# A change to a kernel

A Trainium2 kernel in raw Bass. Each change is traced through the code before it is run; then its result is given, and at the end why.

## The inputs

From the reference program:

~~~python
D_MODEL = 1024
BATCH = 1
SEQ = 256
DEPTH = 2
N_BRANCH = 4
MIX_W = D_MODEL // N_BRANCH
HEAD_DIM = 64
CONV_A_K = 31
NA_HEADS = MIX_W // HEAD_DIM
NA_ROWS = 8
NA_COLS = 16
GRID_W = 64
DIL_HEADS = MIX_W // HEAD_DIM
DIL_PAIRS = ((128, 1), (512, 4), (2048, 16))
SWA_Q_HEADS = MIX_W // HEAD_DIM
SWA_KV_HEADS = SWA_Q_HEADS // 2
SWA_WINDOW = 128
Q_BLOCK = 128
ROPE_THETA = 500000.0
ROPE_DIMS = HEAD_DIM // 4
D_FF = 2816
FFN_CONV_K = 3
EPS = 1e-6
NEG_INF = -1e30
IN_SIZES = (
    N_BRANCH * D_MODEL,
    2 * MIX_W,
    3 * NA_HEADS * HEAD_DIM,
    3 * DIL_HEADS * HEAD_DIM,
    SWA_Q_HEADS * HEAD_DIM,
    2 * SWA_KV_HEADS * HEAD_DIM,
)
N_IN = sum(IN_SIZES)
IN_SPLITS = [int(s) for s in np.cumsum(IN_SIZES)[:-1]]
CTX_LEN = 256
N_MOD = 9
D_MIX = 1024
F_GROUPS = 4
F_GROUP_DIM = 64
F_W = F_GROUPS * F_GROUP_DIM
CONV_HEADS = 4
CONV_HEAD_DIM = 64
CONV_W = CONV_HEADS * CONV_HEAD_DIM
CONV_K = 3
MLA_HEADS = 8
QK_NOPE = 64
QK_ROPE = 32
V_DIM = 64
OFF_F = 0
def setup_inputs(seed=0):
    out = dict(first_inputs(seed))
    for name, value in second_inputs(seed + 1).items():
        if name != "x":
            out[name + "_2"] = value
    return out
def setup_inputs(seed=0):
    import zlib
    import numpy as np
    out = dict(_drawn_inputs(seed))
    spreads = {}
    factors = {'g_mix': 3.826,
     'gate_b': 8.0,
     'a_conv_b': 5.487,
     'a_ln_g': 4.441,
     'a_ln_b': 8.0,
     'na_qn': 8.0,
     'na_kn': 8.0,
     'na_rpb': 3.624,
     'dil_qn': 8.0,
     'dil_kn': 8.0,
     'swa_qn': 8.0,
     'swa_kn': 8.0,
     'swa_sink': 8.0,
     'g_ffn': 2.687,
     'ffn_conv_b': 5.36,
     'ctx_2': 5.291,
     'ffn1_norm_2': 8.0,
     'mix_norm_2': 7.998,
     'q_norm_2': 64.0,
     'w_uq_2': 2.941,
     'kv_norm_2': 64.0,
     'ffn2_norm_2': 64.0,
     'final_norm_2': 8.162}
    for name, (base, spread) in spreads.items():
        noise = np.random.default_rng([zlib.crc32(name.encode()), seed]).standard_normal(out[name].shape)
        drawn = base * np.exp(spread * noise) if base else spread * noise
        out[name] = __import__('jax').numpy.asarray(drawn.astype(out[name].dtype))
    for name, factor in factors.items():
        out[name] = (out[name] * factor).astype(out[name].dtype)
    return out
~~~

## The kernel

This version passes the check below. Parts that the changes do not touch are left out, as marked.

~~~python
from contextlib import ExitStack
import numpy as np
import concourse.bass as bass
from concourse import mybir
ALU = mybir.AluOpType
ACT = mybir.ActivationFunctionType
F32 = mybir.dt.float32
F32R = mybir.dt.float32r
AX_X = mybir.AxisListType.X
P = 128
DEPTH = 2
D = 1024
DC = D // P
SEQ = 256
EPS = 1e-6
DH = 64
BRANCHES = 4
CONV_K = 31
CONV_PAD = CONV_K // 2
GRID_W = 64
NA_ROWS, NA_COLS = 8, 16
RPB_R, RPB_C = 2 * NA_ROWS - 1, 2 * NA_COLS - 1
FF = 2816
FC = FF // P
FH = FC // 2
N_IN = 6656
OFF_A, OFF_NA, OFF_DIL, OFF_SWQ, OFF_SWKV = 4096, 4608, 5376, 6144, 6400
N_MOD = 9
QL, KVL, KR = 384, 256, 32
MLA_H, NOPE, ROPE, VD = 8, 64, 32, 64
IN2 = 1696
MOD_UNITS = N_MOD * D // 256
# ... lines 33 to 39 stand in the diff
MLA_SCALE = float(NOPE + ROPE) ** -0.5
def table_arrays():
    t = {}
    t["ident"] = np.eye(P)
    t["ones"] = np.ones((P, P))
    t["heads"] = np.kron(np.eye(2), np.ones((DH, DH)))
    t["cond_row"] = np.tile(np.eye(32)[:, 0:2], (4, 1))
    pos = np.arange(SEQ)
    inv = np.float32(500000.0) ** (-np.arange(0, 16, 2, dtype=np.float32) / np.float32(16))
    ang = (pos.astype(np.float32)[:, None] * inv[None, :].astype(np.float32)).astype(np.float32).astype(np.float64)
    cos, sin, rot = np.ones((DH, SEQ)), np.zeros((DH, SEQ)), np.zeros((DH, DH))
    for i in range(8):
        cos[i] = cos[i + 8] = np.cos(ang[:, i])
        sin[i] = sin[i + 8] = np.sin(ang[:, i])
        rot[i + 8, i] = -1.0
        rot[i, i + 8] = 1.0
    t["cos1"], t["sin1"], t["rot1"] = np.tile(cos, (2, 1)), np.tile(sin, (2, 1)), np.kron(np.eye(2), rot)
    q = (np.arange(2)[None, :, None] * P + np.arange(P)[:, None, None])
    k = np.arange(SEQ)[None, None, :]
    d = k - q
    count = (abs(d) <= 64).astype(int) + (d % 4 == 0) + (d % 16 == 0)
    t["dil_count"] = count.reshape(P, -1)
    t["dil_bias"] = np.where(count > 0, 0.0, NEG).reshape(P, -1)
    t["swa_bias"] = np.where(abs(d) <= 128, 0.0, NEG).reshape(P, -1)
    w = np.arange(P)[:, None] % GRID_W
# ... lines 65 to 101 left out
def plan_stream(A):
# ... lines 103 to 106 left out
    mod = [Phase(f"2.{l}.mod", MOD_UNITS, (DC, 256), 0, mod_cols(A["w_mod_2"][l]), split=False) for l in range(DEPTH)]
# ... lines 108 to 110 left out
    def gate_up(w, first):
        return [(lambda d, e=e: d[:, :, e * P:(e + 1) * P], cols(w, first + e * FF, P, P)) for e in range(2)]
    for l in range(DEPTH):
        w = A["w_in"][l]
        ph.append(Phase(f"1.{l}.glu", 2, (DC, 256), 2, cols(w, OFF_A, 256, 256)))
        for name, first in (("naq", OFF_NA), ("nak", OFF_NA + 256), ("nav", OFF_NA + 512),
                            ("dilq", OFF_DIL), ("dilk", OFF_DIL + 256), ("dilv", OFF_DIL + 512)):
            ph.append(Phase(f"1.{l}.{name}", 1, (DC, 256), 2, cols(w, first, 256, 256)))
        ph.append(Phase(f"1.{l}.swq", 1, (DC, 256), 2,
                        [(lambda d, e=e: d[:, :, e * DH:(e + 1) * DH], cols(w, OFF_SWQ + h * DH, 0, DH))
                         for e, h in enumerate((0, 2, 1, 3))]))
        ph.append(Phase(f"1.{l}.swkv", 1, (DC, 256), 3, cols(w, OFF_SWKV, 256, 256)))
        ph.append(Phase(f"1.{l}.gates", 16, (DC, 256), 2, cols(w, 0, 256, 256)))
        wb = A["w_branch"][l].rearrange("n (c p) d -> n p c d", p=P)
        ph.append(Phase(f"1.{l}.branch", BRANCHES, (2, D), DC, lambda j, wb=wb: wb[j]))
        ph.append(Phase(f"1.{l}.out", 4, (DC, 256), 2, cols(A["w_out"][l], 0, 256, 256)))
        ph.append(Phase(f"1.{l}.up", FC, (DC, 256), 2, gate_up(A["w_up"][l], 0)))
        for h in range(2):
            dn = A["w_down"][l][h * FH * P:(h + 1) * FH * P, :]
            ph.append(Phase(f"1.{l}.down{h}", DC, (FH, P), 1, cols(dn, 0, P, P)))
    for l in range(DEPTH):
        def ffn(name, w_in, w_out):
            for h in range(2):
                ph.append(Phase(f"{name}.up{h}", FH, (DC, 256), 2, gate_up(w_in, h * FH * P)))
                ph.append(Phase(f"{name}.down{h}", DC, (FH, P), 1, cols(w_out[h * FH * P:(h + 1) * FH * P, :], 0, P, P)))
        ffn(f"2.{l}.ffn1", A["ffn1_w_in_2"][l], A["ffn1_w_out_2"][l])
        w = A["w_in_2"][l]
        ph.append(Phase(f"2.{l}.in", 4, (DC, 256), 2, cols(w, 0, 256, 256)))
        for name, first, width, tiles in (("q01", 1024, 256, 2), ("q2", 1280, 128, 1), ("kv", 1408, 256, 2)):
            ph.append(Phase(f"2.{l}.{name}", 1, (DC, width), tiles, cols(w, first, width, width)))
        ph.append(Phase(f"2.{l}.kr", 1, (DC, P), 1,
                        [(lambda d, e=e: d[:, :, e * KR:(e + 1) * KR], cols(w, 1664, 0, KR)) for e in range(4)]))
        uq = A["w_uq_2"][l].rearrange("(c p) (h d) -> p c h d", p=P, d=NOPE + ROPE)
        ph.append(Phase(f"2.{l}.uq", 2, (QL // P, 384), 3, [
# ... lines 145 to 148 left out
        ph.append(Phase(f"2.{l}.ukv", 1, (KVL // P, D), 8, [
            (lambda d, c=c, a=a: d[:, c, 512 * a:512 * a + 512].rearrange("p (h d) -> p h d", h=MLA_H),
             lambda j, c=c, a=a, ukv=ukv: ukv[:, c, :, NOPE * a:NOPE * a + NOPE])
            for c in range(KVL // P) for a in range(2)]))
        ph.append(Phase(f"2.{l}.out", 4, (DC, 256), 2, cols(A["w_out_2"][l], 0, 256, 256)))
        ffn(f"2.{l}.ffn2", A["ffn2_w_in_2"][l], A["ffn2_w_out_2"][l])
    order, at_s, t = [], 0, 0
    given = mod_order()
    for p in ph:
        p.s0, p.t0 = at_s, t
        at_s += p.n
        t += p.n * p.tiles
        for j in range(p.n):
            p.mods[j] = given.get((p.name, j), [])
            order.append((p, j))
            order += [(mod[l], u) for l, u in p.mods[j]]
    for p in ph + mod:
        p.g, p.landed = [None] * p.n, [None] * p.n
    reached = [0] * RAW
    for g, (p, j) in enumerate(order):
        reached[g % RAW] += 16 * p.loads
        p.g[j], p.landed[j] = g, reached[g % RAW]
    for p, q in zip(ph, ph[1:]):
        p.after = q
    ph[-1].after = None
    return ph, mod, order
# ... lines 175 to 195 stand in the diff
            + [("head", k, 4 + k) for k in range(12)] + [("head", 12, None), ("head", 13, None)])
def steps(eng, n, head=0):
    reps = (n - 1 - head) // 4
    if reps < 2:
        for j in range(n):
            yield j, None
        return
    for j in range(head):
        yield j, None
    with eng.Fori(0, reps) as i:
        for u in range(4):
            yield head + u, i
    for j in range(head + 4 * reps, n):
        yield j, None
def at(base, j, i, k=1):
    return base + k * j if i is None else i * (4 * k) + (base + k * j)
def build(nc, A, out, tables, where):
    phases, mod_phases, order = plan_stream(A)
    by_name = {p.name: p for p in phases}
    rows, column = [], {}
    def param(key, ap):
        column[key] = sum(r.shape[0] for r in rows)
        rows.append(ap)
    def vec(x):
        return x.rearrange("(c p) -> c p", p=P)
    for l in range(DEPTH):
# ... lines 222 to 228 left out
        for k in ("na_qn", "na_kn", "dil_qn", "dil_kn", "swa_qn", "swa_kn"):
            v = A[k][l].rearrange("(a d) -> a d", a=1)
            column[(k, l)] = sum(r.shape[0] for r in rows)
            rows.append(v)
# ... lines 233 to 238 left out
    n_rows = sum(r.shape[0] for r in rows)
# ... lines 240 to 242 left out
    for r in rows:
        done, n = 0, r.shape[0]
        while done < n:
# ... lines 246 to 249 left out
            else:
                pieces.append((b, p0, take, 0, P, r[done:done + take, :]))
            done += take
        r0 += n
    with ExitStack() as ctx:
# ... lines 255 to 283 left out
        def tab(tile, names, name):
            first = where[names[0]][0]
            a, n = where[name]
            return tile[:, a - first:a - first + n]
# ... lines 288 to 291 left out
        with ExitStack() as s1:
# ... lines 293 to 295 left out
            with ExitStack() as s:
                q = sb_in(s)
                t1 = q("t1", [P, sum(where[k][1] for k in BLOCK1)])
                gates = q("gates", [P, BRANCHES * DC, SEQ])
# ... lines 300 to 318 left out
        with ExitStack() as s2:
# ... lines 320 to 329 left out
            with ExitStack() as s:
                q = sb_in(s)
                t2 = q("t2", [P, sum(where[k][1] for k in BLOCK2)])
# ... lines 333 to 352 left out
        sp_ = [psum(f"scores{i}", [P, 512]) for i in range(2)]
# ... lines 354 to 362 left out
        def pcol_at(key, off, j, i):
            if i is None:
# ... lines 365 to 382 left out
        s_root = sem("s_root")
# ... lines 384 to 390 left out
        s_sc = sem("s_sc")
# ... lines 392 to 402 left out
        s_rpbm = sem("s_rpbm")
# ... lines 404 to 406 left out
        s_conv = sem("s_conv")
# ... lines 408 to 424 left out
        s_cond = sem("s_cond")
        s_modmm = sem("s_modmm")
        s_modrow = sem("s_modrow")
        s_modt = sem("s_modt")
        s_modout = sem("s_modout")
# ... lines 430 to 470 left out
        def norm_conv(l):
            return dict(chunks=[[(y1[:, c, :], 0, SEQ)] for c in range(2)], width=SEQ, mat=ones, scale=1.0 / 256,
                        jobs=[(y1[:, c, :], 0, SEQ, pcol(("a_ln_g", l), c), None, y1[:, c, :], None) for c in range(2)])
# ... lines 474 to 476 left out
        def jobs_block1(l):
            out_ = []
            for br in range(3):
                for h in range(4):
# ... lines 481 to 486 left out
                    out_.append(dict(
# ... lines 488 to 494 left out
            return out_
        def jobs_block2(last):
            out_ = []
# ... lines 498 to 501 left out
            for h in range(MLA_H):
                r = slice(DH * (h % 2), DH * (h % 2) + DH)
                for t in range(2):
                    out_.append(dict(both=False, rows=r, pr=pr2, prt=prt2, scores=[score(h, P * t, 0, 512)],
# ... lines 506 to 508 left out
            if not last:
                for h in range(MLA_H):
                    r = slice(DH * (h % 2), DH * (h % 2) + DH)
                    out_.append(dict(both=True, rows=r, pr=pr2, prt=prt2,
# ... lines 513 to 516 left out
            return out_
        slots1 = slots_block1()
        row_turns = -(-row_blocks // 4)
        turned_total = 4 + row_turns + 4 + 4
        def rope_done(l, p):
            return 4 * l + p - 1
        def rope2_done(l, k):
            return 4 * DEPTH + 2 * l + k + 1
        def c2_done(l):
            return sum(2 * (1 if m == DEPTH - 1 else 2) for m in range(l + 1))
        plain_total = 8 * DEPTH + DC
        def norm_mod(l, i, nseg):
            return norm_x(nseg, None, h2_hi, h2_lo,
                          bias=lambda c, s: mods[:, l, 3 * i * DC + c, s:s + 1],
                          gain_of=lambda c, s: mod_gs[:, l, i, c, s:s + 1])
        sg_conv = sm[:, :].rearrange("p (c t) -> p c t", c=2)
        def conv_out(k):
            return hf[:, (k - 1) % 2, 0:SEQ]
        def bank_of(ph, j, m, ring=2):
            if ring == 4 and ph.tiles == DC:
                return (acc, sp_)[m // 2 % 2][(ph.t0 + m) % 2]
            return (sp_ if ring == 4 and j % 2 else acc)[(ph.t0 + ph.tiles * j + m) % 2]
        def down_bank(ph, j):
            pairs = (acc, sp_) if ph.name[0] == "1" else (sp_, acc)
            return pairs[j // 2 % 2][(ph.t0 + j) % 2]
# ... lines 542 to 547 stand in the diff
        block = ctx.enter_context(nc.Block())
        @block.sync
        def _(sp):
            def load(ph, j, g, unit):
                dst = raw[:, g % RAW, 0:ph.el]
                dst = dst.rearrange("p (c n) -> p c n", c=ph.shape[0])
                for where_to, src in ph.parts:
                    sp.dma_start(where_to(dst), src(unit)).then_inc(s_raw[g % RAW], 16)
            def slot_free(g):
                if g < RAW:
                    return
                p, j = order[g - RAW]
                if p.split:
                    sp.wait_ge(s_lo, p.s0 + j + 1)
                else:
                    sp.wait_ge(s_modmm, mod_at(p, j) + 1)
            for ph in phases:
                head = ph.n if any(ph.mods.values()) else 0
                if head == 0 and ph.n > 2 * RAW:
                    for p, j in (order[g - RAW] for g in ph.g[0:RAW]):
                        if not p.split:
                            sp.wait_ge(s_modmm, mod_at(p, j) + 1)
                for j, i in steps(sp, ph.n, head):
                    if i is None:
                        slot_free(ph.g[j])
                        load(ph, j, ph.g[j], j)
                        for l, u in ph.mods[j]:
                            mod = mod_phases[l]
                            slot_free(mod.g[u])
                            load(mod, u, mod.g[u], u)
# ... lines 578 to 584 left out
        def _(pool):
# ... lines 586 to 594 left out
            for l in range(DEPTH):
# ... lines 596 to 610 left out
                ph = by_name[f"1.{l}.branch"]
                for j in range(1, BRANCHES):
                    for m in range(0, DC, 4):
# ... lines 614 to 616 left out
                        pool.tensor_tensor(gates[:, m:m + 4, :], gates[:, m:m + 4, :], gates[:, DC * j + m:DC * j + m + 4, :],
# ... lines 618 to 627 left out
        def _(pe):
# ... lines 629 to 637 left out
            def norm(spec):
                if len(spec["chunks"]) == DC:
                    n("sq", sum(len(parts) for parts in spec["chunks"]))
                    pe.wait_ge(s_sum, n("sum", DC))
                    if n("norm"):
                        pe.wait_ge(s_root, n("norm"))
                    if n("mod"):
                        pe.wait_ge(s_modout, n("mod"))
                    pe.matmul(stat[:, 0:spec["width"]], spec["mat"], rstd[:, 0:spec["width"]], start=True, stop=True)\
                      .then_inc(s_total, 1)
                    n("norm", 1)
                    return
                for c, parts in enumerate(spec["chunks"]):
                    k = n("sq", len(parts))
                    pe.wait_ge(s_sq, k)
                    if c == 0 and n("norm"):
                        pe.wait_ge(s_root, n("norm"))
                    pe.matmul(stat[:, 0:spec["width"]], spec["mat"], sq[:, n("sum") % 2, 0:spec["width"]],
                              start=(c == 0), stop=(c == len(spec["chunks"]) - 1)).then_inc(s_sum, 1)
                    n("sum", 1)
                n("norm", 1)
# ... lines 659 to 710 left out
            def scores(a, job):
# ... lines 712 to 714 left out
                bank = sp_[b % 2]
# ... lines 716 to 744 left out
            def mod_unit(l, u):
                k = n("mod", 1) - 1
                g = mod_phases[l].g[u]
                pe.wait_ge(s_raw[g % RAW], mod_phases[l].landed[u])
                if k >= 2:
                    pe.wait_ge(s_modout, k - 1)
                for c in range(DC):
                    r = slice(32 * (c % 4), 32 * (c % 4) + 32)
                    ins = pe.matmul(mod_bank(k)[r, 0:256], cond[:, c, :], raw[:, g % RAW, c * 256:(c + 1) * 256],
                                    start=(c < 4), stop=(c >= 4))
                ins.then_inc(s_modmm, 1)
            def mod_turn():
                k = n("modt", 1) - 1
                pe.wait_ge(s_modrow, k + 1)
                for m in range(2):
                    ins = pe.matmul(mod_bank(k)[:, 256 + 2 * m:258 + 2 * m], mod_row[:, k % 2, m * P:(m + 1) * P],
                                    cond_row, start=True, stop=True)
                ins.then_inc(s_modt, 1)
# ... lines 763 to 766 left out
            norm(norm_x(1, ("g_mix", 0), h1_hi, h1_lo))
# ... lines 768 to 771 left out
            for l in range(DEPTH):
                nm = f"1.{l}."
                if l:
                    norm(norm_x(1, ("g_mix", l), h1_hi, h1_lo))
                for j in range(2):
                    unit(nm + "glu", j, None, h1_hi, h1_lo, SEQ, plain(256), fresh=1 if j == 0 else 0)
                for name in ("naq", "nak", "nav", "dilq", "dilk", "dilv", "swq"):
                    ph = by_name[nm + name]
                    if name in ("nav", "dilv"):
                        pe.wait_ge(s_lo, ph.s0 + 1)
                        for tok in range(2):
                            values(ph.t0 + tok, h1_hi, h1_lo, 0, DC, tok,
                                   lambda w, s, k: w[:, s, k * 256:k * 256 + 256], ph.s0 % 2, 256)
                    else:
                        unit(nm + name, 0, None, h1_hi, h1_lo, SEQ, plain(256))
                ph = by_name[nm + "swkv"]
                pe.wait_ge(s_lo, ph.s0 + 1)
                pe.wait_ge(s_accfree, ph.t0 - 1)
                for k in range(DC):
                    bank, cols = acc[ph.t0 % 2][:, 0:SEQ], slice(k * 256, k * 256 + P)
                    pe.matmul(bank, whi[:, ph.s0 % 2, cols], h1_hi[:, k, :], start=(k == 0), stop=False)
                    pe.matmul(bank, whi[:, ph.s0 % 2, cols], h1_lo[:, k, :], start=False, stop=False)
                    ins = pe.matmul(bank, wlo[:, ph.s0 % 2, cols], h1_hi[:, k, :], start=False, stop=(k == DC - 1))
                ins.then_inc(s_acc, 1)
                for tok in range(2):
                    values(ph.t0 + 1 + tok, h1_hi, h1_lo, 0, DC, tok,
                           lambda w, s, k: w[:, s, k * 256 + P:k * 256 + 256], ph.s0 % 2, P)
                jobs = jobs_block1(l)
                pe.wait_ge(s_tab1, 16 * (l + 1))
                pe.wait_ge(s_rpb, 16 * 16 * (l + 1))
# ... lines 802 to 808 stand in the diff
                        pe.wait_ge(s_conv, 2 * l + 1)
                        pe.wait_ge(s_root, n("norm"))
                        for c in range(2):
                            ins = pe.matmul(stat[:, 0:SEQ], ones, y1[:, c, :], start=(c == 0), stop=(c == 1))
                        ins.then_inc(s_mean, 1)
                    if kind == "var":
                        norm(norm_conv(l))
                    if kind == "head" and k < 12:
                        if k == 0:
                            pe.wait_ge(s_roped, 4 * (l + 1))
                            pe.wait_ge(s_accfree, by_name[nm + "gates"].t0)
                            pe.wait_ge(s_rpbm, 4 * (l + 1))
# ... lines 821 to 840 stand in the diff
                            pe.wait_ge(s_roped, rope_done(l, k) - 1)
                        w = 512 if k < 5 else 256
                        pe.matmul(rotp[:, 0:w], tab(t1, BLOCK1, "rot1"), head_tiles(k), start=True, stop=True).then_inc(s_rot, 1)
# ... lines 844 to 850 stand in the diff
                for j in range(BRANCHES):
                    if j == 0:
                        pe.wait_ge(s_ylo, l + 1)
                        pe.wait_ge(s_olo, n("job"))
                    unit(nm + "branch", j, None, br_hi, br_lo, SEQ,
                         lambda w, s, m, k: w[:, s, k * D + m * P:k * D + m * P + P], c0=2 * j, ring=4)
                pe.wait_ge(s_mixlo, 2 * (l + 1))
                for j in range(4):
                    unit(nm + "out", j, None, h1_hi, h1_lo, SEQ, plain(256))
                norm(norm_x(1, ("g_ffn", l), h1_hi, h1_lo))
                for j, i in steps(pe, FC, 2):
                    unit(nm + "up", j, i, h1_hi, h1_lo, SEQ, plain(256), ring=4, fresh=1 if j == 0 else 0)
                for h in range(2):
                    if l == DEPTH - 1:
                        pe.wait_ge(s_cx, 16)
                        for c in (4 * h, 4 * h + 2):
                            turn([cstage[:, t, (c + e) * P:(c + e + 1) * P] for e in range(2) for t in range(2)])
                    down(nm + f"down{h}", a1_hi, a1_lo, SEQ, h * FH, n("alo", FH) - FH)
            for l in range(DEPTH):
                nm = f"2.{l}."
                last = l == DEPTH - 1
                def ffn(name, nseg, norm_spec):
                    norm(norm_spec)
                    for h in range(2):
                        for j, i in steps(pe, FH, 2):
# ... lines 876 to 879 left out
                norm(norm_mod(l, 1, 2))
# ... lines 881 to 887 left out
                norm(norm_rows(qr, 3, T, ("q_norm_2", l), h2_hi, h2_lo, 4))
                unit(nm + "kr", 0, None, h2_hi, h2_lo, 512, plain(P))
                norm(norm_rows(kvr, 2, 512, ("kv_norm_2", l), h2_hi, h2_lo, 2))
                pe.wait_ge(s_tab2, 16 * (l + 1))
                for seg in range(1 if last else 2):
# ... lines 893 to 897 left out
                    for ch in range(2):
                        if f:
                            pe.wait_ge(s_f1e, 2 * f)
                        for nt in range(2):
                            ins = pe.matmul(sp_[ch][:, nt * 256:(nt + 1) * 256],
# ... lines 903 to 949 left out
                mine = mods_block2(l)
                pe.wait_ge(s_root, n("norm"))
                scores(0, jobs[0])
                for k in range(len(jobs) + 2):
                    if k + 1 < len(jobs):
                        scores(k + 1, jobs[k + 1])
                    if 0 <= k - 1 < len(mine):
                        mod_turn()
                    if k < len(mine):
                        mod_unit(1, mine[k])
# ... lines 960 to 966 left out
            norm(norm_final())
# ... lines 968 to 974 left out
        def _(act):
# ... lines 976 to 980 left out
            def copy(out_, in_, **kw):
                return act.activation(out_, in_, ACT.Copy, **kw)
            def round_next(name, j, i):
                ph = by_name[name]
                to, e = next_unit(ph, j)
                if to is None:
# ... lines 987 to 992 left out
            def mod_rows():
                k = n("mod", 1) - 1
                act.wait_ge(s_modmm, k + 1)
                if k >= 2:
                    act.wait_ge(s_modt, k - 1)
                copy(mod_row[:, k % 2, :], mod_bank(k)[:, 0:256]).then_inc(s_modrow, 1)
# ... lines 999 to 1007 left out
            def squares(spec, ready=()):
                for s_, v in ready:
                    act.wait_ge(s_, v)
                for parts in spec["chunks"]:
                    k = n("sum", 1)
                    if k > 2:
                        act.wait_ge(s_sum, k - 2)
                    for src, lo_, w in parts:
                        act.activation(sq[:, (k - 1) % 2, lo_:lo_ + w], src, ACT.Square).then_inc(s_sq, 1)
            def take_root(spec):
                k = n("norm", 1)
                if len(spec["chunks"]) == DC:
                    act.wait_ge(s_total, n("total", 1))
                else:
                    act.wait_ge(s_sum, n("sum"))
# ... lines 1023 to 1026 left out
                act.activation(root[:, 0:spec["width"]], stat[:, 0:spec["width"]], ACT.Sqrt,
                               bias=eps[:, 0:1], scale=spec["scale"]).then_inc(s_root, 1)
            def round_norm(spec):
                for src, lo_, w, g_, b_, hi, lo in spec["jobs"]:
                    if lo is None:
# ... lines 1032 to 1035 left out
                    if b_ is None:
# ... lines 1037 to 1039 left out
            def norm(spec, ready=()):
                squares(spec, ready)
# ... lines 1042 to 1047 left out
            def exps(a, job, masked):
# ... lines 1049 to 1054 left out
                if job["sink"] is not None:
                    act.activation(esink[:, b % 2, :], npeak[:, b % 2, :], ACT.Exp, bias=job["sink"])
                for t in range(seg):
                    src = sm[:, t * w:(t + 1) * w] if masked else sp_[b % 2][:, t * w:(t + 1) * w]
                    dst = job["pr"][:, b % 2, t * w:(t + 1) * w]
                    kw = dict(bias=npeak[:, b % 2, t:t + 1], scale=1.0 if masked else MLA_SCALE)
                    if job["count"] is None:
# ... lines 1062 to 1081 left out
            squares(norm_x(1, ("g_mix", 0), h1_hi, h1_lo), [(s_turned, 4)])
# ... lines 1083 to 1085 left out
            for l in range(DEPTH):
# ... lines 1087 to 1089 left out
                else:
                    norm(norm_x(1, ("g_mix", l), h1_hi, h1_lo), [(s_accfree, by_name[nm + "glu"].t0)])
                ph = by_name[nm + "glu"]
                round_next(nm + "glu", 0, None)
                act.wait_ge(s_pad1, 2 * (l + 1))
                for m in range(2):
                    tile_out(ph.t0 + m, u1[:, m, CONV_PAD:CONV_PAD + SEQ], SEQ, scale=0.5).then_inc(s_accfree, 1)
                round_next(nm + "glu", 1, None)
                for m in range(2):
                    t = ph.t0 + 2 + m
                    act.wait_ge(s_acc, t + 1)
                    act.activation(y1[:, m, :], acc[t % 2][:, 0:SEQ], ACT.Tanh, scale=0.5).then_inc(s_accfree, 1)
                for q_, name in enumerate(("naq", "nak", "nav", "dilq", "dilk", "dilv", "swq", "swkv")):
                    round_next(nm + name, 0, None)
                    ph = by_name[nm + name]
                    for m in range(ph.tiles):
                        if name in ("nav", "dilv"):
                            dst = v1[:, m, 256 * (q_ // 3):256 * (q_ // 3) + 256]
                        elif name == "swkv" and m >= 1:
                            dst = v1[:, m - 1, 512:640]
                        else:
                            first = {"naq": 0, "nak": 2, "dilq": 4, "dilk": 6, "swq": 8, "swkv": 10}[name]
                            dst = qk[:, first + m, :]
                        tile_out(ph.t0 + m, dst, P if name == "swkv" and m >= 1 else SEQ).then_inc(s_accfree, 1)
                if l == 0:
                    act.wait_ge(s_condzero, 1)
                    act.wait_ge(s_turned, 4 + row_turns)
                    for s, key in enumerate(("c", "c_ctx")):
                        a = column[key]
# ... lines 1119 to 1131 stand in the diff
                        act.activation(sg_conv, y1[:, :, :], ACT.Tanh, scale=0.5).then_inc(s_zt, 1)
                    if gate is not None:
                        round_next(nm + "gates", gate, None)
# ... lines 1135 to 1141 stand in the diff
                            t = ph.t0 + 2 * gate + m
                            act.wait_ge(s_acc, t + 1)
                            act.activation(gates[:, 2 * gate + m, :], acc[t % 2][:, 0:SEQ], ACT.Tanh, scale=0.5,
                                           bias=pcol(("gate_b", l), 2 * gate + m)).then_inc(s_accfree, 1)
                    if kind == "head" and k == 1:
                        act.wait_ge(s_ya, l + 1)
# ... lines 1148 to 1155 stand in the diff
                for c in range(2):
                    act.wait_ge(s_mix, 6 * l + 5 + c)
                    copy(h1_hi[:, 4 * c:4 * c + 4, :], gates[:, 4 * c:4 * c + 4, :], scale=0.5).then_inc(s_mixhi, 1)
                for j in range(4):
                    round_next(nm + "out", j, None)
                norm(norm_x(1, ("g_ffn", l), h1_hi, h1_lo), [(s_accfree, by_name[nm + "up"].t0)])
                ph = by_name[nm + "up"]
                wcol = lambda tap, half, j, i: pcol_at(("ffn_conv_w", l), tap * 2 * FC + half * FC, j, i)
                for j, i in steps(act, FC, 2):
                    round_next(nm + "up", j, i)
                    if j >= 1:
                        act.wait_ge(s_accfree, at(ph.t0, j, i, 2))
                        act.activation(sg1[:, (j - 1) % 2, :], cg[:, (j - 1) % 2, :], ACT.Silu).then_inc(s_silu, 1)
                    if j >= 2:
                        act.wait_ge(s_af, at(FC * l - 1, j, i))
                        dst = a1_hi[:, j - 2, :] if i is None else a1_hi[:, bass.ds(i * 4 + (j - 2), 1), :].rearrange("p a t -> p (a t)")
                        copy(dst, af1[:, j % 2, :]).then_inc(s_ahi, 1)
                    act.wait_ge(s_acc, at(ph.t0 + 2, j, i, 2))
                    for half, dst in enumerate((cg, cu)):
                        act.activation(dst[:, j % 2, :], bank_of(ph, j, half, 4)[:, 0:SEQ], ACT.Identity, scale=wcol(1, half, j, i),
                                       bias=pcol_at(("ffn_conv_b", l), half * FC, j, i)).then_inc(s_cen, 1)
                j = FC
                act.wait_ge(s_accfree, ph.t0 + 2 * FC)
                act.activation(sg1[:, (j - 1) % 2, :], cg[:, (j - 1) % 2, :], ACT.Silu).then_inc(s_silu, 1)
                for j in (FC, FC + 1):
# ... lines 1181 to 1189 left out
            for l in range(DEPTH):
                nm = f"2.{l}."
                last = l == DEPTH - 1
                def ffn(name, nseg, spec, ready):
                    norm(spec, ready)
# ... lines 1195 to 1208 left out
                norm(norm_mod(l, 1, 2), [(s_accfree, by_name[nm + "in"].t0)])
# ... lines 1210 to 1227 left out
                for name, dst, w in (("q01", lambda m: qr[:, m, 0:T], T), ("q2", lambda m: qr[:, 2, 0:T], T),
# ... lines 1229 to 1231 left out
                    if name == "kv":
                        squares(q_norm, [(s_accfree, ph.t0)])
                    if name == "kr":
                        squares(kv_norm, [(s_accfree, ph.t0)])
# ... lines 1236 to 1241 left out
                for seg in range(nseg):
                    f = n("four", 1)
                    for ch in range(2):
# ... lines 1245 to 1247 left out
                        copy(fab[:, ch, :, :], sp_[ch][:, :].rearrange("p (a b) -> p a b", a=2)).then_inc(s_f1e, 1)
# ... lines 1249 to 1269 left out
                for k in range(len(jobs) + 2):
                    if k < len(jobs):
                        exps(k, jobs[k], False)
                    if k < len(mods_block2(l)):
                        mod_rows()
# ... lines 1275 to 1282 left out
            squares(norm_final(), [(s_accfree, p_.t0 + p_.n * p_.tiles)])
# ... lines 1284 to 1288 left out
        def _(dve):
# ... lines 1290 to 1292 left out
            def rest_next(name, j, i):
                ph = by_name[name]
                to, e = next_unit(ph, j)
                if to is None:
# ... lines 1297 to 1317 left out
            def scale_norm(spec, added=False):
                if not added:
                    add_squares(spec)
                k = n("norm", 1)
                w_ = spec["width"]
                dve.wait_ge(s_root, k)
# ... lines 1324 to 1326 left out
                late = None
                def rest(job, k):
# ... lines 1329 to 1331 left out
                    if b_ is None:
# ... lines 1333 to 1335 left out
                for job in spec["jobs"]:
                    src, lo_, w, g_, b_, hi, lo = job
                    r = rstd[:, lo_:lo_ + w]
                    if lo is None:
# ... lines 1340 to 1345 left out
                    if late:
                        rest(*late)
                    late = (job, k)
                if late:
                    rest(*late)
            def peaks(a, job, masked):
# ... lines 1352 to 1354 left out
                if masked:
# ... lines 1356 to 1358 left out
                    dve.scalar_tensor_tensor(sm[:, :], sp_[b % 2][:, :], DH ** -0.5, job["bias"], ALU.mult, ALU.add)
                    settle()
                    src = sm[:, :]
                else:
                    src = sp_[b % 2][:, :]
                dve.tensor_reduce(peak[:, b % 2, 0:seg], src.rearrange("p (s k) -> p s k", s=seg), AX_X, ALU.max)
                settle()
                if job["sink"] is not None:
# ... lines 1367 to 1371 left out
            def normalise(a, job):
# ... lines 1373 to 1377 left out
                if job["count"] is not None:
# ... lines 1379 to 1383 left out
                if job["sink"] is not None:
# ... lines 1385 to 1402 left out
            def mod_out():
                k = n("mod", 1) - 1
                l, u = divmod(k, MOD_UNITS)
                dve.wait_ge(s_modt, k + 1)
                first = column[("b_mod_2", l)] + 2 * u
                dve.tensor_tensor(mods[:, l, 2 * u:2 * u + 2, :],
                                  mod_bank(k)[:, 256:260].rearrange("p (m s) -> p m s", m=2),
                                  par[:, first:first + 2].rearrange("p (m a) -> p m a", a=1).broadcast_to([P, 2, 2]),
                                  ALU.add).then_inc(s_modout, 1)
# ... lines 1412 to 1431 left out
            for l in range(DEPTH):
# ... lines 1433 to 1439 left out
                    dve.scalar_tensor_tensor(u, y1[:, m, :], 1.0, u, ALU.add, ALU.mult)
                settle()
                taps = [(j, m) for j in range(CONV_K) for m in range(2)]
                names = ("naq", "nak", "nav", "dilq", "dilk", "dilv", "swq", "swkv")
                for q_, name in enumerate(names):
                    rest_next(nm + name, 0, None)
                    for j, m in taps[q_ * len(taps) // 8:(q_ + 1) * len(taps) // 8]:
                        w = pcol(("a_conv_w", l), 2 * j + m)
                        u = u1[:, m, j:j + SEQ]
                        if j == 0:
                            dve.tensor_scalar(y1[:, m, :], u, w, pcol(("a_conv_b", l), m), ALU.mult, ALU.add)
                        else:
                            if m == 0:
                                settle()
                            ins = dve.scalar_tensor_tensor(y1[:, m, :], u, w, y1[:, m, :], ALU.mult, ALU.add)
                    if q_ == 7:
                        ins.then_inc(s_conv, 1)
                dve.wait_ge(s_tab1, 16 * (l + 1))
                if l == 0:
                    dve.wait_ge(s_sink, 32)
                mask = tab(t1, BLOCK1, "na_bias").rearrange("p (a c) -> p a c", a=1).broadcast_to([P, 8, GRID_W])
                for h in range(4):
                    dve.wait_ge(s_flip, 4 * l + h + 1)
                    dve.tensor_tensor(rpb[:, h, :].rearrange("p (b c) -> p b c", c=GRID_W),
# ... lines 1464 to 1470 stand in the diff
                        dve.wait_ge(s_mean, l + 1)
                        for m in range(2):
                            ins = dve.scalar_tensor_tensor(y1[:, m, :], stat[:, 0:SEQ], -1.0 / 256, y1[:, m, :],
                                                           ALU.mult, ALU.add)
                        ins.then_inc(s_conv, 1)
                    if kind == "var":
                        scale_norm(norm_conv(l))
                        settle()
                        for m in range(2):
                            ins = dve.tensor_scalar(y1[:, m, :], y1[:, m, :], pcol(("a_ln_b", l), m), None, ALU.add)
                        ins.then_inc(s_zb, 1)
                    if kind == "head" and k == 0:
                        dve.wait_ge(s_zt, l + 1)
                        dve.scalar_tensor_tensor(y1[:, :, :], sg_conv, 1.0, y1[:, :, :], ALU.add, ALU.mult).then_inc(s_ya, 1)
                    if kind == "head" and k < 12:
                        peaks(k, jobs[k], True)
                    if kind == "head":
# ... lines 1488 to 1503 stand in the diff
                        if k >= 2:
                            c_, s_ = (tab(t1, BLOCK1, w).rearrange("p (a t) -> p a t", a=1).broadcast_to([P, tiles, SEQ])
                                      for w in ("cos1", "sin1"))
                            dve.wait_ge(s_rot, n("rot", 1))
                            rt = hf[:, 0, 0:tiles * SEQ].rearrange("p (a t) -> p a t", a=tiles)
                            dve.tensor_tensor(rt, rotp[:, 0:tiles * SEQ].rearrange("p (a t) -> p a t", a=tiles), s_, ALU.mult)
# ... lines 1510 to 1516 stand in the diff
                ph = by_name[nm + "branch"]
                for j in range(BRANCHES):
                    rest_next(nm + "branch", j, None)
                    for m in range(DC):
                        t = ph.t0 + DC * j + m
                        dve.wait_ge(s_acc, t + 1)
                        gate = gates[:, DC * j + m, :]
                        dve.scalar_tensor_tensor(gate, gate, 1.0, bank_of(ph, j, m, 4)[:, 0:SEQ], ALU.add, ALU.mult).then_inc(s_accfree, 1)
                for c in range(2):
                    dve.wait_ge(s_mixhi, 2 * l + c + 1)
                    s = slice(4 * c, 4 * c + 4)
                    dve.scalar_tensor_tensor(h1_lo[:, s, :], gates[:, s, :], 0.5, f32(h1_hi[:, s, :]),
                                             ALU.mult, ALU.subtract).then_inc(s_mixlo, 1)
                ph = by_name[nm + "out"]
                for j in range(4):
                    rest_next(nm + "out", j, None)
                    for m in range(2):
                        t = ph.t0 + 2 * j + m
                        dve.wait_ge(s_acc, t + 1)
                        dve.tensor_tensor(x[:, 2 * j + m, :], acc[t % 2][:, 0:SEQ], x[:, 2 * j + m, :], ALU.add).then_inc(s_accfree, 1)
                scale_norm(norm_x(1, ("g_ffn", l), h1_hi, h1_lo))
                wcol = lambda tap, half, j, i: pcol_at(("ffn_conv_w", l), tap * 2 * FC + half * FC, j, i)
                def value(j):
                    b = j % 2
                    dve.tensor_tensor(af1[:, b, :], sg1[:, b, :], cu[:, b, :], ALU.mult).then_inc(s_af, 1)
                def rest_a(j, i):
                    hi, lo = ((w[:, j, :] if i is None else w[:, bass.ds(i * 4 + j, 1), :].rearrange("p a t -> p (a t)"))
# ... lines 1544 to 1575 left out
            for l in range(DEPTH):
# ... lines 1577 to 1585 left out
                def ffn(name, nseg, spec, s_i):
                    scale_norm(spec)
                    T = nseg * SEQ
                    for h in range(2):
                        base = alo0 + n("up", FH) - FH
                        ph = by_name[f"{name}.up{h}"]
                        def part(w, j, i):
                            return w[:, j, 0:T] if i is None else w[:, bass.ds(i * 4 + j, 1), 0:T].rearrange("p a t -> p (a t)")
# ... lines 1594 to 1675 left out
                for k in range(len(jobs) + 2):
# ... lines 1677 to 1679 left out
                    if 0 <= k - 1 < len(mods_block2(l)):
                        mod_out()
# ... lines 1682 to 1698 left out
def kernel(**inputs):
# ... lines 1700 to 1703 left out
    for name in _INS:
        a = np.ascontiguousarray(inputs[name])
        arrays[f"in_{name}_dram"] = a
        args[name] = nc.dram_tensor(f"in_{name}_dram", a.shape, F32, kind="ExternalInput").ap()
    tables, where = table_arrays()
    arrays["tables_dram"] = tables
    tables_ap = nc.dram_tensor("tables_dram", tables.shape, F32, kind="ExternalInput").ap()
    out = nc.dram_tensor("out_0_dram", (1, SEQ, D), F32, kind="ExternalOutput").ap()
# ... lines 1712 to 1714 left out
~~~

## The check

Each version is built for the chip and then run in the instruction-level simulator with its race detector on. The run must end, and the outputs must be finite and agree with the reference within bounds. A version can fail by a data race, a semaphore race, a deadlock, NaN or inf, wrong values, a read of memory that it has not written, or a refusal by the build. The simulator fills memory that was never written with NaN and refuses most reads of bytes that still belong to an earlier tile. The race detector takes semaphore waits and drains, with what follows from them, as order. Queue order serves between TensorE's matmuls and transposes, except in the row-tile case below; on another engine it does not order a compute instruction's write after an earlier compute instruction's read, whatever the distance. It also counts as data races, when nothing orders them, two engines on one PSUM bank and 32-partition quadrant, reads included; two matmuls from different row tiles of one tiling mode into one bank and quadrant; and two Pool instructions in which different Q7 cores both read or both write the same 16 partitions, the cores being counted from each operand's start partition. A wait on an engine's compute instruction covers its earlier compute instructions. Most reads of SBUF or PSUM bytes last written under another tensor's name are refused, padding included.

## Change 1, to the kernel above

~~~diff
--- before.py
+++ after.py
@@ -33,7 +33,7 @@
 MOD_HALF = MOD_UNITS // 2
 MOD_AHEAD = 24
 MOD_GROUP = MOD_UNITS // 3
-MOD_TWICE = (2, 4, 6, 8)
+MOD_HEADS = (1, 3, 5, 7)
 UNIT = 2048
 RAW = 4
 NEG = -1e30
@@ -175,21 +175,25 @@
 def mod_order():
     given, u = {}, 0
     for l in range(DEPTH):
-        for kind, k, gate in slots_block1():
-            if kind == "head":
-                behind = (f"1.{l}.gates", gate + 1) if gate is not None and gate < 15 else (f"1.{l}.branch", 0)
-                units = mods_block1(l, k)
-                given.setdefault(behind, []).extend((0, e) for e in units)
-                u += len(units)
+        rounded = 0
+        for (kind, k, gate), units in zip(slots_block1(), mods_block1(l)):
+            rounded = rounded if gate is None else gate + 1
+            behind = (f"1.{l}.gates", rounded) if rounded < 16 else (f"1.{l}.branch", 0)
+            given.setdefault(behind, []).extend((0, e) for e in units)
+            u += len(units)
     assert u == MOD_UNITS
     for l in range(DEPTH):
         given[(f"2.{l}.out", 0)] = [(1, u) for u in mods_block2(l)]
     return given
 def mods_block2(l):
     return range(MOD_AHEAD) if l == 0 else range(MOD_AHEAD, MOD_UNITS)
-def mods_block1(l, k):
-    first = l * MOD_HALF + k + sum(1 for e in MOD_TWICE if e < k)
-    return list(range(first, first + (2 if k in MOD_TWICE else 1)))
+def mods_block1(l):
+    out_, u = [], l * MOD_HALF
+    for kind, k, gate in slots_block1():
+        units = 2 if kind in ("prep", "mean") else 1 if kind == "head" and k in MOD_HEADS else 0
+        out_.append(list(range(u, u + units)))
+        u += units
+    return out_
 def slots_block1():
     return ([("prep", 0, 0), ("prep", 1, None), ("prep", 2, 1), ("prep", 3, None), ("prep", 4, 2), ("prep", 5, None),
              ("mean", 0, 3), ("var", 0, None)]
@@ -542,6 +546,8 @@
         def next_unit(ph, j):
             return (ph, j + 1) if j + 1 < ph.n else (ph.after, 0)
         def mod_bank(u):
+            if u < MOD_UNITS and u % MOD_HALF < MOD_HALF - len(MOD_HEADS):
+                return sp_[u % 2]
             return (stat, rotp)[u % 2]
         def mod_at(p, u):
             return mod_phases.index(p) * MOD_UNITS + u
@@ -802,7 +808,8 @@
                 for h in range(4):
                     pe.matmul((sp_[0], sp_[1], ptp, op_)[h][:, :], tab(t1, BLOCK1, "flip"), rpb[:, h, :],
                               start=True, stop=True).then_inc(s_flip, 1)
-                for kind, k, gate in slots1:
+                late = []
+                for (kind, k, gate), here in zip(slots1, mods_block1(l)):
                     if kind == "prep":
                         norm(norm_heads(l, k))
                     if kind == "mean":
@@ -821,20 +828,10 @@
                             scores(0, jobs[0])
                         if k + 1 < 12:
                             scores(k + 1, jobs[k + 1])
-                    if kind == "head":
-                        mine = mods_block1(l, k)
-                        if k == 0:
-                            pe.wait_ge(s_cond, 2)
-                            pe.wait_ge(s_root, n("norm"))
-                        else:
-                            mod_turn()
-                        mod_unit(0, mine[0])
+                    for u in late:
+                        mod_turn()
                     if gate is not None:
                         unit(nm + "gates", gate, None, h1_hi, h1_lo, SEQ, plain(256))
-                    if kind == "head":
-                        for u in mine[1:]:
-                            mod_turn()
-                            mod_unit(0, u)
                     if kind == "prep" and k >= 2:
                         pe.wait_ge(s_plain, n("plain", 1) + 2)
                         if n("rot"):
@@ -844,7 +841,14 @@
                         n("rot", 1)
                     if kind == "head":
                         attend(jobs, k)
-                mod_turn()
+                    if kind == "prep" and k == 0:
+                        pe.wait_ge(s_cond, 2)
+                        pe.wait_ge(s_rpbm, 4 * (l + 1))
+                    if kind == "head" and k == 0:
+                        pe.wait_ge(s_root, n("norm"))
+                    for u in here:
+                        mod_unit(0, u)
+                    late = here
                 n("job", 12)
                 n("plain", 4)
                 ph = by_name[nm + "branch"]
@@ -1119,13 +1123,19 @@
                         act.activation(cond[:, :, s:s + 1], par[:, a:a + DC].rearrange("p (c a) -> p c a", a=1),
                                        ACT.Silu).then_inc(s_cond, 1)
                 jobs = jobs_block1(l)
-                for kind, k, gate in slots1:
+                late = []
+                for (kind, k, gate), here in zip(slots1, mods_block1(l)):
                     if kind == "prep":
                         act.wait_ge(s_accfree, by_name[nm + "gates"].t0) if k == 0 else None
                         squares(norm_heads(l, k))
+                    if kind == "var":
+                        squares(norm_conv(l), [(s_conv, 2 * l + 2)])
+                    if kind != "head":
+                        for u in late:
+                            mod_rows()
+                    if kind == "prep":
                         take_root(norm_heads(l, k))
                     if kind == "var":
-                        squares(norm_conv(l), [(s_conv, 2 * l + 2)])
                         take_root(norm_conv(l))
                     if kind == "head" and k == 0:
                         act.wait_ge(s_zb, l + 1)
@@ -1135,7 +1145,9 @@
                     if kind == "head" and k < 12:
                         exps(k, jobs[k], True)
                     if kind == "head":
-                        mod_rows()
+                        for u in late:
+                            mod_rows()
+                    late = here
                     if gate is not None:
                         ph = by_name[nm + "gates"]
                         for m in range(2):
@@ -1148,8 +1160,6 @@
                         copy(br_hi[:, 0:2, :], y1[:, :, :], scale=0.5).then_inc(s_yhi, 1)
                     if kind == "head":
                         attend(jobs, k)
-                        for u in mods_block1(l, k)[1:]:
-                            mod_rows()
                 n("job", 12)
                 for j in range(BRANCHES):
                     round_next(nm + "branch", j, None)
@@ -1464,7 +1474,8 @@
                                       (sp_[0], sp_[1], ptp, op_)[h][:, :].rearrange("p (b c) -> p b c", c=GRID_W),
                                       mask, ALU.add).then_inc(s_rpbm, 1)
                 jobs = jobs_block1(l)
-                for kind, k, gate in slots1:
+                late = []
+                for (kind, k, gate), here in zip(slots1, mods_block1(l)):
                     if kind == "prep":
                         scale_norm(norm_heads(l, k))
                     if kind == "mean":
@@ -1488,16 +1499,15 @@
                         attend(jobs, k)
                     if gate is not None:
                         rest_next(nm + "gates", gate, None)
-                    if kind == "head" and k >= 1:
+                    for u in late:
                         mod_out()
+                    late = here
                     if kind == "head" and k == 1:
                         dve.wait_ge(s_yhi, l + 1)
                         dve.scalar_tensor_tensor(br_lo[:, 0:2, :], y1[:, :, :], 0.5, f32(br_hi[:, 0:2, :]),
                                                  ALU.mult, ALU.subtract).then_inc(s_ylo, 1)
                     if kind == "head":
                         attend_rest(jobs, k)
-                        for u in mods_block1(l, k)[1:]:
-                            mod_out()
                     if kind == "prep":
                         tiles = 2 if k < 5 else 1
                         pair = qk[:, 2 * k:2 * k + tiles, :]
@@ -1510,7 +1520,6 @@
                             dve.tensor_tensor(pair, pair, c_, ALU.mult)
                             settle()
                             dve.tensor_tensor(pair, pair, rt, ALU.add).then_inc(s_roped, 1)
-                mod_out()
                 if l == DEPTH - 1:
                     mod_finish(0, range(3))
                 n("job", 12)
~~~

### Trace

1. Hunks in diff order.
- Constants: `MOD_TWICE` goes, `MOD_HEADS = (1, 3, 5, 7)` comes.
- `mod_order`, `mods_block1`: the units move from heads to two behind each prep and the mean, and one behind heads 1, 3, 5, 7. This alters the load order through `raw`.
- `mod_bank`: some units now use `sp_[u % 2]`, the scores banks.
- PE loop: `mod_turn` for `late`, then the gates unit, rotation and attend, then `mod_unit` for `here`, with waits on `s_cond`, `s_rpbm` and `s_root`. The tail `mod_turn()` is gone.
- ACT loop: `squares`, then `mod_rows` for `late`, then `take_root`. For heads, `mod_rows` follows exps.
- DVE loop: `mod_out` for `late` after `rest_next`. The tail `mod_out()` is gone.

2. Unit counts. MOD_UNITS = 9*1024/256 = 36 and MOD_HALF = 18. Six preps and one mean at 2 units give 14, and four heads give 4, so 18 per layer. Layer 0 has 0..17 and layer 1 has 18..35, so `assert u == MOD_UNITS` holds. `late` is empty when the loop ends, since the last unit of a layer (17) belongs to head 7 and is turned in head 8. The removed tail calls are therefore covered.

3. Banks. `u % 18 < 14` selects `sp_`: units 0..13 and 18..31. Units 14..17 and 32..35 take `(stat, rotp)[u % 2]`, and block 2's units do so as well when k >= 36. In block 1, k equals the unit number, so the test fits the counter.

4. Could the load ring deadlock? Slot prep 0 has gate 0, so `rounded` = 1 and units 0, 1 go behind gates 1; prep 1 has no gate, so units 2, 3 go there too. The order is gates1, m0, m1, m2, m3, gates2. With RAW = 4, m3 needs the slot of gates1, freed by `s_lo`, which `rest_next(gates, 0)` raises in DVE's prep 0. Gates2 needs m0's slot, freed by `s_modmm` 1 at the end of PE's prep 0, and gates2 is rounded only in prep 2. Middle: the mean has gate 3, so units 12, 13 sit behind gates 4, which is rounded in that same slot. Last: head 7 has gate 11, so unit 17 is behind gates 12. Each unit is loaded behind a weight rounded no later than its own slot, so no cycle shows.

5. Handshake, first trips. PE prep 0 ends with `mod_unit(0, 0)` and `mod_unit(0, 1)`, into `sp_[0]` and `sp_[1]`. In prep 1, ACT does squares and then `mod_rows` (s_modmm >= 1, 2). PE does its norm, then `mod_turn` (s_modrow >= 1, 2). DVE does `scale_norm`, then `mod_out` (s_modt >= 1, 2). PE's unit 2 waits for s_modout >= 1, and unit 3 for >= 2. ACT's `mod_rows` comes ahead of `take_root` and depends only on matmuls PE issued in the previous slot. PE's norm needs ACT's squares, which are ahead of `mod_rows`. No wait points backwards.

6. Are the `sp_` banks free at unit 0? The flips wrote `sp_[0]`, `sp_[1]`, and DVE read them with `.then_inc(s_rpbm, 1)`. The new `pe.wait_ge(s_rpbm, 4 * (l + 1))` in prep 0 precedes the units. Closed. Between units the pair alternates, and `pe.wait_ge(s_modout, k - 1)` keeps unit k behind the read of unit k-2, which has the same bank.

7. `mod_row[:, k % 2]` is rewritten only after `act.wait_ge(s_modt, k - 1)`. For `stat` at unit 14 (head 1), PE passed `pe.wait_ge(s_root, n("norm"))` at head 0, so ACT's last root read is done. For `rotp` at unit 15 (head 3), DVE's last rotation read comes before the final `s_roped` increment, and head 0 waited for `4 * (l + 1)`. Both close.

8. Hand-over from units to scores: is each `sp_` read by `mod_out` over before `scores(0)` writes? PE's mean slot ends with units 12 (`sp_[0]`) and 13 (`sp_[1]`). PE's var slot: `norm(norm_conv(l))`, then two `mod_turn()`, writing `mod_bank(12)[:, 256:260]` and `mod_bank(13)[:, 256:260]`. Var has no gate and no unit, so PE goes straight to head 0.

9. PE's waits there are `s_roped >= 4 * (l + 1)`, `s_accfree >= gates.t0` and `s_rpbm >= 4 * (l + 1)`. By line number, `scores(0, jobs[0])` follows directly. DVE raised s_roped in the prep slots, before var. `s_accfree` of gates.t0 was met before the preps, and s_rpbm at the flips. None of them follows `mod_out` of units 12 and 13.

10. DVE's var slot is `scale_norm(norm_conv(l))`, which waits for `s_root`, then settle, then `ins.then_inc(s_zb, 1)`, then `mod_out` twice. ACT issues `mod_rows` for 12 and 13 before `take_root(norm_conv(l))`. So PE can finish both turns when s_modrow reaches 14, while DVE still waits for the root. Then PE writes `sp_[0]`, 512 columns wide (DVE reads `sp_[b % 2][:, :]`), over the columns 256:260 that `mod_out` has yet to read. `scores(1, ...)` does the same to `sp_[1]`.

11. Might another wait cover this? The last s_modout wait PE passed is unit 13's, at 12, which covers outputs 0..11. The s_modout wait in `norm` sits in the branch for `len(spec["chunks"]) == DC`, while norm_conv has 2 chunks. The next one is unit 14's (>= 13), at the end of head 1, after scores(0), (1) and (2). The opening lines of `scores` are left out; the explicit s_rpbm wait ahead of `scores(0)` suggests that function does not guard the first use of these banks. Nothing printed orders the two.

12. The PSUM page wants accesses of two engines to one bank and quadrant guarded by a semaphore; TensorE writes against VectorE reads collide. Here all four quadrants of `sp_[0]` are shared by the scores write and DVE's read. Beyond the collision, the start of the scores group can replace the transposed modulation values.

13. Remaining places: `mod_finish(0, range(3))` stays after every `mod_out` of the last layer. `s_cond` is waited for before unit 0, and ACT's Silu for it comes before its slot loop. At layer 1, unit 18 waits for s_modout >= 17 and s_rpbm >= 8. The same hand-over hole recurs with units 30 and 31.

14. Weighing: counts, loads and handshake hold. The hand-over from units 12, 13 to `scores(0)` and `scores(1)` has no printed wait, and the race detector needs one whatever the timing. It is met first in layer 0's head 0. Wrong values would be only a consequence. The forecast is a data race on the `sp_` banks; the residual doubt lies in the left-out opening of `scores`.

Verdict before the run: it fails with a data race (chance of passing: 7 in 100).

### Result

The version failed with a data race.

~~~text
PsumBankConflict: PSUM bank conflict (core 0): DVE READ(scores0) and the earlier PE WRITE(scores0) both use PSUM bank 4, partitions 0-31, and nothing orders them: the earlier instruction is PE instruction #880 and engine DVE is only synchronized with PE instructions through #876.
Prior Instruction I-2563 :  PE Matmult out=[dt.float32@scores0_set+256:[[512, 128], [1, 256]]] in=[dt.float32@qk_set+512:[[2816, 64], [1, 256]], dt.float32@qk_set+128:[[2816, 64], [1, 128]]] start_tensor_calc=True stop_tensor_calc=True tile_size=(64, 128) tile_position=(0, 0)  update:S[s_sc]++1
Current Instruction I-20341 : DVE TensorTensor wait:S[s_modt]>=13 out=[dt.float32@mods_set+48:[[288, 128], [1, 4]]] in=[dt.float32@scores0_set+256:[[512, 128], [1, 4]], dt.float32@par_set+351:[[896, 128], [1, 2], [0, 2]]] op=AluOpType.add  update:S[s_modout]++1
~~~

## Trying a fix

Steps 8 to 11 found this. The DVE `TensorTensor` with `S[s_modt]>=13` is unit 12's `mod_out`; the PE `Matmult` #880 raising `S[s_sc]` belongs to `scores`. DVE knows PE only through #876. PE needs `s_modout` for both units before `scores(0)`, in each layer.

~~~diff
--- before.py
+++ after.py
@@ -826,4 +826,5 @@
                             pe.wait_ge(s_accfree, by_name[nm + "gates"].t0)
                             pe.wait_ge(s_rpbm, 4 * (l + 1))
+                            pe.wait_ge(s_modout, n("mod"))
                             scores(0, jobs[0])
                         if k + 1 < 12:
~~~

The wait asks for 14 in layer 0 and 32 in layer 1, so it covers DVE's reads of both `sp_` banks before `scores(0)` and `scores(1)`. DVE needs the root and both turns for these outputs; PE has issued that work in the var slot, so no cycle appears. Later units use `stat` and `rotp`, freed by existing waits. The main risk is a second fault in left-out lines that this race hid. Chance of passing: 87 in 100.

The patched version passed the check.

The run confirms that a wait for 14, and at layer 1 for 32, outputs before `scores(0)` leaves no reported fault and no deadlock; the patched version was not run on a chip. The patch cures the fault. It gives up the overlap of those scores with the last `mod_out` reads and with what DVE does before them in the var slot, since `mod_out` there comes after `scale_norm(norm_conv(l))`, which waits for ACT's root. The older wait on `s_rpbm` in head 0 stays, though prep 0 now has the same one. The left-out lines that the forecast feared showed no second fault.

## Why change 1 failed

The deciding rule is the checker's, as the message words it: two engines on one bank and quadrant with nothing ordering them. Before the change the units stayed in `stat` and `rotp`, so the `s_rpbm` wait was enough for the scores banks.

A chip could be harmed: the PSUM page makes such overlap in time a collision, and even without overlap `mod_out()` would read scores in place of unit 12 whenever the matmul came first (not run).

The trace in hindsight. The forecast was right, and by the true cause. Steps 8 to 11 decided it, and they hold.

Step 11 rested on the left-out opening of `scores`, reasoning from the explicit `s_rpbm` wait that it "does not guard the first use of these banks"; the result settles that for `scores(0)`. The same hole for unit 13 in `sp_[1]`, and for units 30 and 31 at layer 1 (step 13), was not reported separately. The patched version closes them, since its wait covers all units issued so far. Its pass also agrees with the ring and handshake counts of steps 2 to 7.

To carry over. When a change moves scratch results into a PSUM bank that another stage reuses, check that the next writer waits for the last reader of the new contents, since the waits already in place may cover only the bank's former user.
